# A change to a kernel

A Trainium2 kernel in raw Bass. Each change is traced through the code before it is run; then its result is given, and at the end why.

## The inputs

From the reference program:

~~~python
D_MODEL = 2048
BATCH = 1
SEQ = 256
DEPTH = 1
HEAD_DIM = 128
N_HEADS_DSA = 8
N_HEADS_MOBA = 8
KV_LATENT = 256
IDX_HEADS = 16
IDX_DIM = 64
DSA_TOPK_MAX = 256
MOBA_BLOCK = 256
MOBA_TOPK_MAX = 3
N_MEM = 256
N_HEADS_MEM = 4
D_FF = -(-8 * D_MODEL // (3 * 256)) * 256
ATTN_Q_BLOCK = 128
MOBA_Q_BLOCK = 64
DSA_WIDTH = N_HEADS_DSA * HEAD_DIM
MOBA_WIDTH = N_HEADS_MOBA * HEAD_DIM
MEM_WIDTH = N_HEADS_MEM * HEAD_DIM
SPLIT_SIZES = (DSA_WIDTH, KV_LATENT, IDX_HEADS * IDX_DIM, IDX_DIM, IDX_HEADS,
               MOBA_WIDTH, MOBA_WIDTH, MOBA_WIDTH, D_MODEL, D_MODEL)
IN_WIDTH = sum(SPLIT_SIZES)
ALPHA = (2.0 * DEPTH) ** 0.25
BETA = (8.0 * DEPTH) ** -0.25
LN_EPS = 1e-5
CHUNK = 64
Q_BLOCK = 128
N_HEADS = 4
BRANCH_W = N_HEADS * HEAD_DIM
N_BRANCH = 3
LEFT_CHUNKS = 8
BAND = (LEFT_CHUNKS + 1) * CHUNK
MAX_REL = 128
N_REL = 2 * MAX_REL + 1
QKVG_COLS = N_BRANCH * 4 * BRANCH_W
IN_COLS = QKVG_COLS + N_HEADS + N_BRANCH * D_MODEL
EPS = 1e-6
NEG = -1e30
def setup_inputs(seed=0):
    out = dict(first_inputs(seed))
    for name, value in second_inputs(seed + 1).items():
        if name != "x":
            out[name + "_2"] = value
    return out
def setup_inputs(seed=0):
    import zlib
    import numpy as np
    out = dict(_drawn_inputs(seed))
    spreads = {}
    factors = {'b_gate': 8.0,
     'kv_norm_g': 8.0,
     'idx_k_norm_g': 8.0,
     'idx_k_norm_b': 8.0,
     'norm_g_2': 7.067,
     'b_f_2': 64.0,
     'b_gate_2': 8.0,
     'qk_norm_g_2': 8.0}
    for name, (base, spread) in spreads.items():
        noise = np.random.default_rng([zlib.crc32(name.encode()), seed]).standard_normal(out[name].shape)
        drawn = base * np.exp(spread * noise) if base else spread * noise
        out[name] = __import__('jax').numpy.asarray(drawn.astype(out[name].dtype))
    for name, factor in factors.items():
        out[name] = (out[name] * factor).astype(out[name].dtype)
    return out
~~~

## The kernel

This version passes the check below. Parts that the changes do not touch are left out, as marked.

~~~python
from contextlib import ExitStack, contextmanager
import concourse.bass as bass
from concourse import mybir
F32 = mybir.dt.float32
F32R = mybir.dt.float32r
ACT = mybir.ActivationFunctionType
ALU = mybir.AluOpType
AX = mybir.AxisListType
ds = bass.ds
P = 128
S = 256
R = S // P
D = 2048
KT = D // P
HD = 128
NB = 512
GK = 2
# ... lines 18 to 26 left out
ALPHA = 2.0 ** 0.25
# ... lines 28 to 46 left out
LN_FILL = (3, 6, 3, 4, 5)
# ... lines 48 to 63 left out
class Counts:
    def __init__(self, engine, per):
        self.engine, self.per, self.local, self.loop_at = engine, per, {}, None
        self.base = {name: 1 for names in TOKENS.values() for name in names}
    def value(self, name, back=0):
        fixed = self.base.get(name, 0) + self.local.get(name, 0) - back
        if self.loop_at is None:
            return fixed
        i, key = self.loop_at
        step = self.per.get((key, name), 0)
        assert fixed > 0 or step == 0 or self.per.get("counting"), (key, name, fixed)
        return fixed + i * step if step else fixed
    def next(self, name, n=1):
        self.local[name] = self.local.get(name, 0) + n
        return self.value(name)
    def mark(self, mark, name):
        self.per[("mark", mark)] = self.value(name)
    def at(self, mark):
        return self.per.get(("mark", mark), 1)
# ... lines 83 to 100 left out
def two_blocks(nc, a, out, per):
    ctx = ExitStack()
    with ctx:
        def sb(name, shape, dt=F32):
            return ctx.enter_context(nc.sbuf_tensor("b_" + name, shape, dt))
        sems = {}
        def sem(name):
            if name not in sems:
                sems[name] = ctx.enter_context(nc.semaphore("s_" + name))
            return sems[name]
# ... lines 111 to 113 left out
        x_hi = sb("x_hi", [P, KT, S], F32R)
        x_lo = sb("x_lo", [P, KT, S], F32R)
        vec_a = sb("vec_a", [P, D])
        vec_b = sb("vec_b", [P, D])
        ident = sb("ident", [P, P])
# ... lines 119 to 122 left out
        nat = sb("nat", [P, R, NB])
# ... lines 124 to 136 left out
        stats = sb("stats", [P, R, 4, 6])
        mv = sb("mv", [P, R, 2])
        sd = sb("sd", [P, R * 4])
        rstd = sb("rstd", [P, R * 4])
# ... lines 141 to 143 left out
        mem_max = sb("mem_max", [P, H_MEM, R])
        mem_sum = sb("mem_sum", [P, H_MEM, R])
# ... lines 146 to 152 stand in the diff
        (qi_st, relu_s, score, lat_nat, lat_t, kidx2, kidx_t, w_uk_st, bias_d, bias_m, w_idx, kv_g,
         ik_g, ik_b) = shared(
# ... lines 155 to 175 left out
        g_col = sb("g_col", [P, KT], F32)
# ... lines 177 to 185 left out
        x_res = sb("x_res", [P, R, D])
# ... lines 187 to 198 left out
        ps = ctx.enter_context(nc.psum_tensor("b_ps", [P, 8, NB], F32))
        ACC, TP, SC, AUX, PT, OT = 0, 2, 4, 5, 6, 7
        MEM_SC, MEM_PT = (SC, AUX, PT, OT), (TP, TP + 1, SC, AUX)
# ... lines 202 to 207 stand in the diff
            return x.rearrange("p a n -> p (a n)")
        def width(g):
            return FIRST_W if isinstance(g, int) and 1 <= g // (KT // GK) < 2 else NB
        @block.sync
        def _(sp):
# ... lines 213 to 229 left out
            def x_chunk(n):
                cols = slice(n * NB, (n + 1) * NB)
# ... lines 232 to 296 left out
        def _(pool):
            c = Counts("pool", per)
            def load(dst, src, name, **how):
                pool.dma_start(dst, src, **how).then_inc(sem(name), 16)
            def rows(v):
                return v.partition_broadcast(P)
            pool.memset(ident[:, :], 0.0).then_inc(sem("pool_step"), 1)
            pool.wait_ge(sem("pool_step"), c.next("pool_step"))
            pool.affine_select(out=ident[:, :], in_=ident[:, :], compare_op=ALU.not_equal, fill=1.0,
                               base=0, pattern=[[-1, P]], channel_multiplier=1).then_inc(sem("ident"), 1)
# ... lines 307 to 309 left out
            pool.memset(ones[:, :], 1.0).then_inc(sem("pool_step"), 1)
            pool.wait_ge(sem("pool_step"), c.next("pool_step"))
            pool.memset(causal[:, :], 0.0).then_inc(sem("pool_step"), 1)
            pool.wait_ge(sem("pool_step"), c.next("pool_step"))
            pool.memset(strict_t[:, :], 0.0).then_inc(sem("pool_step"), 1)
            pool.wait_ge(sem("pool_step"), c.next("pool_step"))
            pool.memset(lower[:, :], 1.0).then_inc(sem("pool_step"), 1)
            pool.wait_ge(sem("pool_step"), c.next("pool_step"))
            pool.iota(bias_m[:, 0:P], pattern=[[1, P]], base=0, channel_multiplier=-1,
                      allow_small_or_imprecise_dtypes=True).then_inc(sem("pool_step"), 1)
            pool.wait_ge(sem("pool_step"), c.next("pool_step"))
            pool.iota(bias_m[:, P:CW], pattern=[[1, S]], base=-P, channel_multiplier=-1,
                      allow_small_or_imprecise_dtypes=True).then_inc(sem("pool_step"), 1)
            pool.wait_ge(sem("pool_step"), c.next("pool_step"))
# ... lines 324 to 326 left out
                    .then_inc(sem("pool_step"), 1)
                pool.wait_ge(sem("pool_step"), c.next("pool_step"))
                pool.affine_select(out=bias_m[:, lo:hi], in_=bias_m[:, lo:hi], compare_op=ALU.is_ge,
                                   fill=NEG, base=t * P, pattern=[[-1, hi - lo]], channel_multiplier=1)\
                    .then_inc(sem("pool_step"), 1)
                pool.wait_ge(sem("pool_step"), c.next("pool_step"))
# ... lines 333 to 335 left out
                    .then_inc(sem("pool_step"), 1)
                pool.wait_ge(sem("pool_step"), c.next("pool_step"))
            pool.affine_select(out=lower[:, :], in_=lower[:, :], compare_op=ALU.is_ge, fill=0.0,
                               base=0, pattern=[[-1, P]], channel_multiplier=1).then_inc(sem("pool_step"), 1)
            pool.wait_ge(sem("pool_step"), c.next("pool_step"))
            pool.memset(score[:, :], 0.0).then_inc(sem("const"), 1)
            side = S - 1 - MAX_REL
            row = gate_b[0:H_B2, 0, 0:2 * S - 1]
# ... lines 344 to 346 left out
                pool.tensor_copy(edge, row[:, at:at + 1].to_broadcast([H_B2, side])).then_inc(sem("pool_step"), 1)
                pool.wait_ge(sem("pool_step"), c.next("pool_step"))
            load(ext, row, "ext")
            pool.wait_ge(sem("tp_free"), c.at("q_idx"))
# ... lines 351 to 367 left out
            def stage_heads(name, n, q_src, v_src):
                with c.loop(pool, name, n) as i:
                    pool.wait_ge(sem("s_done"), i + c.at(name + "s"))
                    pool.tensor_copy(q_st[:, :], flat(q_src[:, ds(i, 1), :])).then_inc(sem("q_staged"), 1)
                    pool.wait_ge(sem("o_done"), i + c.at(name + "o"))
                    pool.tensor_copy(v_st[:, :, :], v_src[:, :, ds(i * HD, HD)]).then_inc(sem("v_staged"), 1)
            def merge(name, merged, gate, tiles):
                with c.loop(pool, name, D // NB) as i:
                    cols = ds(i * NB, NB)
                    for r in range(R):
                        pool.wait_ge(sem(f"tile_out{r}"), i + tiles + 1)
# ... lines 379 to 382 left out
            pool.wait_ge(sem("s_done"), H_MOBA + c.at("mobas"))
# ... lines 384 to 386 left out
            pool.wait_ge(sem("tile_out1"), c.at("merged"))
            load(vec_a[:, :], rows(a["ln_g"][0, :]), "vec")
            load(vec_b[:, :], rows(a["ln_b"][0, :]), "vec")
            pool.wait_ge(sem("tp_free"), c.at("fed"))
# ... lines 391 to 396 stand in the diff
            load(wf[:, :, :], a["w_in_2"][:, C_F:C_F + H_B2].rearrange("(t p) n -> p t n", p=P), "small2")
            pool.memset(upto[:, :, :], 1.0).then_inc(sem("pool_step"), 1)
            pool.wait_ge(sem("pool_step"), c.next("pool_step"))
            for t in range(R):
# ... lines 401 to 427 stand in the diff
            load(vec_a[:, :], rows(a["b_gate_2"][0, 0:D]), "vec")
            pool.wait_ge(sem("ext"), 32)
            for n in range(3):
                pool.wait_ge(sem("tp_free"), c.at(f"q2_{n}"))
                pool.wait_ge(sem("tile_out1"), c.at(f"v2_{n}"))
                stage_heads(f"branch{n}", H_B2, q2_t if n < 2 else k2_t, v2)
                if n < 2:
                    pool.wait_ge(sem("tile_out1"), c.at(f"gates2_{n}"))
                    load(vec_a[:, :], rows(a["b_gate_2"][0, (n + 1) * D:(n + 2) * D]), "vec")
                if n == 0:
                    pool.wait_ge(sem("s_read"), c.at("forget"))
                    pool.wait_ge(sem("tile_out1"), c.at("ups0") + 4)
# ... lines 440 to 449 left out
        def _(pe):
            c = Counts("pe", per)
            mm, T = nc.tensor.matmul, nc.tensor.transpose
# ... lines 453 to 509 left out
                pe.wait_ge(sem("tp_free"), c.value("tp_free"))
# ... lines 511 to 516 left out
                            ins.then_inc(sem("tp_done"), 1)
# ... lines 518 to 523 left out
            def feed_batch(src, t):
                for kk in range(2):
                    for r in range(R):
                        ins = T(ps[:, TP + t % 2, kk * S + r * P:kk * S + (r + 1) * P],
                                src[:, r, (2 * t + kk) * P:(2 * t + kk + 1) * P], ident[:, :])
                ins.then_inc(sem("tp_done"), 1)
                c.next("tp_free")
            def keep_warm(n):
                for _ in range(n):
                    T(ps[:, OT, 0:P], ident[:, :], ident[:, :])
            def feed_weights(src, ready, **how):
                pe.wait_ge(sem("tp_free"), c.value("tp_free"))
# ... lines 536 to 542 left out
                def before(j):
                    issued = min(j + 2, KT // 2)
                    pe.wait_ge(sem("tp_free"), c.value("tp_free", issued - j - 1))
                def after(j):
                    if j + 2 < KT // 2:
                        ready(j + 2)
                        feed_batch(src, j + 2)
# ... lines 550 to 588 stand in the diff
                for r in range(R):
                    c.next(f"tile_out{r}")
# ... lines 591 to 605 left out
            def weigh(bank, col, v0, v1):
                mm(ps[:, bank, col:col + S], v0, probs_t[:, 0:S], start=True, stop=False)
                return mm(ps[:, bank, col + P:col + S], v1, probs_t[:, S:CW], start=False, stop=True)
# ... lines 609 to 616 left out
            pe.wait_ge(sem("ident"), 1)
# ... lines 618 to 632 left out
                pe.wait_ge(sem("tp_free"), c.value("tp_free"))
# ... lines 634 to 636 left out
                T(ps[:, TP, S:S + P], kidx2[:, 0, :], ident[:, :]).then_inc(sem("tp_done"), 1)
# ... lines 638 to 641 left out
                ins.then_inc(sem("tp_done"), 1)
# ... lines 643 to 725 left out
                pe.wait_ge(sem("tp_free"), c.value("tp_free", 0 if t == 0 else 1))
# ... lines 727 to 736 left out
            def fed_by(batches):
                def before(j):
                    issued = KT // 2 - len([q for q in batches if q >= j])
                    pe.wait_ge(sem("tp_free"), c.value("tp_free", issued - j - 1))
# ... lines 741 to 751 left out
                        feed_one(mem_nat, batches[j])
                return hook
# ... lines 754 to 760 stand in the diff
                        chunk_of(batches[j])
                        feed_one(x_res, batches[j])
# ... lines 763 to 766 left out
            weights(before=lambda j: pe.wait_ge(sem("tp_free"), x_fed + j + 1), hook=feed_x(FED_X[1]))
# ... lines 768 to 784 left out
                    pe.wait_ge(sem("tp_free"), c.value("tp_free"))
# ... lines 786 to 829 left out
                        pe.wait_ge(sem("tp_free"), c.value("tp_free"))
# ... lines 831 to 884 left out
                pe.wait_ge(sem("tp_free"), c.value("tp_free"))
# ... lines 886 to 925 left out
        def _(act):
            c = Counts("act", per)
            def split():
                g = c.value("hi")
                if isinstance(g, int) and g >= N_GROUPS:
                    return
                slot = (c.base.get("hi", 0) + c.local.get("hi", 0)) % SLOTS
                parts = 2 if isinstance(g, int) and (width(g) == FIRST_W or G_UV <= g < G_UV + H_DSA * HD // NB) else 1
                act.wait_ge(sem(f"landed{slot}"), c.next(f"landed{slot}", 16 * parts))
                used = c.value("hi", SLOTS - 1)
                if some(used):
                    act.wait_ge(sem("w_used"), used)
                n = width(g)
                act.activation(w_hi[:, slot, :, 0:n], stage[:, slot, :, 0:n], ACT.Copy)\
                   .then_inc(sem("hi"), 1)
                c.next("hi")
# ... lines 942 to 958 left out
                        act.wait_ge(sem("tp_done"), c.value("tp_done"))
# ... lines 960 to 968 left out
            def hi_batch(dst, t, scale=None):
                act.wait_ge(sem("tp_done"), c.next("tp_done"))
                if scale is None:
                    ins = act.activation(dst, ps[:, TP + t % 2, :].rearrange("p (k s) -> p k s", k=2), ACT.Copy)
                else:
                    for k in range(2):
                        ins = act.activation(dst[:, k, :], ps[:, TP + t % 2, k * S:(k + 1) * S], ACT.Identity,
                                             scale=scale[:, 2 * t + k:2 * t + k + 1])
                ins.then_inc(sem("hi_t"), 1)
# ... lines 978 to 980 left out
            def hi_rows(t, r, scale=None):
                act.wait_ge(sem("tp_done"), c.next("tp_done"))
# ... lines 983 to 985 left out
                if scale is None:
                    ins = act.activation(dst, src, ACT.Copy)
                else:
                    for k in range(2):
# ... lines 990 to 1007 stand in the diff
                act.wait_ge(sem("var"), c.next("var"))
                act.activation(x, x, ACT.Sqrt).then_inc(sem("root"), 1)
            def exps():
                act.wait_ge(sem("nmax"), c.next("nmax"))
                c.next("s_read")
                for t, (lo, hi) in enumerate(TILE_COLS):
                    ins = act.activation(logits[:, 0, lo:hi], logits[:, 0, lo:hi], ACT.Exp,
                                         bias=nmax[:, t:t + 1], accum_out=rsum[:, t:t + 1])
                ins.then_inc(sem("exp_done"), 1)
            def probs_out(used):
                act.wait_ge(sem("t_done"), c.next("t_done"))
                act.wait_ge(sem(used), c.value(used))
                act.activation(probs_t[:, 0:CW], ps[:, PT, 0:CW], ACT.Copy).then_inc(sem("pt_ready"), 1)
            def out_hi(dst):
                act.wait_ge(sem("o_done"), c.next("o_done"))
                act.activation(dst, ps[:, OT, 0:S], ACT.Copy).then_inc(sem("oh_done"), 1)
# ... lines 1024 to 1152 left out
            def mem_exps(h):
                act.wait_ge(sem("nmax"), c.next("nmax"))
                for r in range(R):
                    ins = act.activation(mem_exp[h][:, r * S:(r + 1) * S],
                                         ps[:, MEM_SC[h], r * S:(r + 1) * S], ACT.Exp, scale=SCALE,
                                         bias=mem_max[:, h, r:r + 1], accum_out=mem_sum[:, h, r:r + 1])
# ... lines 1159 to 1184 left out
            for b in range(4):
                weights(kts=4)
# ... lines 1187 to 1193 stand in the diff
                weights()
                skip_block()
            def product_hi(i):
                hi_part(lambda t: ff_h[:, ds(i * 4 + 2 * t, 2), :], 2)
            for f0, nf in FFN_PARTS:
# ... lines 1199 to 1203 left out
                if nf == 4:
                    with c.loop(act, f"ffn_out{f0}", 3):
                        weights(kts=4 * nf)
                        skip_block()
                else:
# ... lines 1209 to 1224 stand in the diff
                    ins = act.activation(logits[:, r, :], x_res[:, r, n * NB:(n + 1) * NB], ACT.Square,
                                         accum_out=ssq[:, r * 4 + n:r * 4 + n + 1])
                    ins.then_inc(sem("squares"), 1)
                    act.wait_ge(sem("squares"), c.next("squares"))
            def log1p_exp(x, src, count):
                act.wait_ge(sem(count), c.next(count))
                act.activation(x, src, ACT.Abs).then_inc(sem("act_step"), 1)
                act.wait_ge(sem("act_step"), c.next("act_step"))
                act.activation(x, x, ACT.Exp, scale=-1.0).then_inc(sem("act_step"), 1)
                act.wait_ge(sem("act_step"), c.next("act_step"))
                act.activation(x, x, ACT.Ln, bias=1.0).then_inc(sem("ln_done"), 1)
            for n in range(3):
                def q_norm(j):
# ... lines 1238 to 1244 stand in the diff
                    weights()
                to_nat(ACT.Identity, rms)
                c.next("tp_done", 2)
# ... lines 1248 to 1306 left out
        def _(dve):
            c = Counts("dve", per)
            def split():
                g = c.value("lo_done")
                if isinstance(g, int) and g >= N_GROUPS:
                    return
                slot = (c.base.get("lo_done", 0) + c.local.get("lo_done", 0)) % SLOTS
                dve.wait_ge(sem("hi"), c.next("hi"))
                n = width(g)
                dve.tensor_tensor(w_lo[:, slot, :, 0:n], stage[:, slot, :, 0:n],
                                  w_hi[:, slot, :, 0:n].bitcast(F32), ALU.subtract).then_inc(sem("lo_done"), 1)
                c.next("lo_done")
# ... lines 1319 to 1337 left out
                    dve.wait_ge(sem("tp_done"), c.next("tp_done"))
# ... lines 1339 to 1343 left out
                    ins.then_inc(sem("tp_free"), 1)
                    c.next("tp_free")
            def lo_batch(hi, lo, t, scale=None):
                dve.wait_ge(sem("hi_t"), c.next("hi_t"))
                if scale is None:
                    ins = dve.tensor_tensor(lo, ps[:, TP + t % 2, :].rearrange("p (k s) -> p k s", k=2),
                                            hi.bitcast(F32), ALU.subtract)
                else:
                    for k in range(2):
                        ins = dve.scalar_tensor_tensor(
                            out=lo[:, k, :], in0=ps[:, TP + t % 2, k * S:(k + 1) * S],
                            scalar=scale[:, 2 * t + k:2 * t + k + 1], in1=hi[:, k, :].bitcast(F32),
                            op0=ALU.mult, op1=ALU.subtract)
                ins.then_inc(sem("tp_free"), 1)
                c.next("tp_done")
                c.next("tp_free")
# ... lines 1360 to 1363 left out
                dve.wait_ge(sem("hi_t"), c.next("hi_t"))
# ... lines 1365 to 1374 left out
                ins.then_inc(sem("tp_free"), 1)
# ... lines 1376 to 1380 left out
                dve.reciprocal(rstd[:, 0:n], sd[:, 0:n]).then_inc(sem("dve_step"), 1)
                dve.wait_ge(sem("dve_step"), c.next("dve_step"))
# ... lines 1383 to 1390 left out
                ins.then_inc(sem("dve_step"), 1)
                dve.wait_ge(sem("dve_step"), c.next("dve_step"))
# ... lines 1393 to 1395 left out
                dve.reciprocal(rinv[:, :], rsum[:, :]).then_inc(sem("dve_step"), 1)
                dve.wait_ge(sem("dve_step"), c.next("dve_step"))
# ... lines 1398 to 1407 left out
            def gates_in(gate, vec, i, by=None):
                for r in range(R):
                    tile_done(r)
                    out_, bias = gate[:, r, ds(i * NB, NB)], vec[:, ds(i * NB, NB)]
# ... lines 1412 to 1416 left out
                    ins.then_inc(sem(f"tile_out{r}"), 1)
# ... lines 1418 to 1420 left out
            def gated_at(gate, merged, cols, add):
                dve.wait_ge(sem("gate_ready"), c.next("gate_ready"))
                for r in range(R):
                    tile_done(r)
                    dst = gate if add else merged
                    dve.tensor_tensor(dst[:, r, cols], ps[:, ACC + r, :], gate[:, r, cols], ALU.mult)\
                       .then_inc(sem(f"tile_out{r}"), 1)
                    c.next(f"tile_out{r}")
            def residual(i, alpha, stat, rows=range(R)):
                cols = ds(i * NB, NB)
                for r in rows:
                    tile_done(r)
                    x = x_res[:, r, cols]
                    dve.scalar_tensor_tensor(out=x, in0=x, scalar=alpha, in1=ps[:, ACC + r, :],
# ... lines 1435 to 1443 stand in the diff
                    dve.scalar_tensor_tensor(out=x, in0=x, scalar=mv[:, r, 0:1], in1=vec_a[:, cols],
                                             op0=ALU.subtract, op1=ALU.mult).then_inc(sem("dve_step"), 1)
                    c.next("dve_step")
            def rescale(cols, rows=range(R)):
                for r in rows:
                    x = x_res[:, r, cols]
                    dve.wait_ge(sem("dve_step"), c.value("dve_step", rows[-1] - r))
                    ins = dve.scalar_tensor_tensor(out=x, in0=x, scalar=rstd[:, r:r + 1], in1=vec_b[:, cols],
# ... lines 1452 to 1491 stand in the diff
                        split()
                    c.next("w_used")
                    if 1 < j < KT // GK - 2:
                        lo_batch(x_hi[:, 2 * j + 4:2 * j + 6, :], x_lo[:, 2 * j + 4:2 * j + 6, :], j + 2, scale)
            def norm_root(vecs):
                for r in range(R):
                    dve.bn_aggr(mv[:, r, :], flat(stats[:, r, :, :])).then_inc(sem("dve_step"), 1)
                    dve.wait_ge(sem("dve_step"), c.next("dve_step"))
                dve.wait_ge(sem("vec"), vecs)
# ... lines 1501 to 1504 left out
                dve.reciprocal(rstd[:, 0:R], sd[:, 0:R]).then_inc(sem("norm_ready"), 1)
                dve.wait_ge(sem("norm_ready"), c.next("norm_ready"))
                rescale(slice(0, NB // 2)).then_inc(sem("chunk"), 1)
            def norm_chunk(n):
                cols = slice(NB // 2, NB) if n == 0 else slice(NB, 2 * NB)
                centre(cols)
                rescale(cols).then_inc(sem("chunk"), 1)
# ... lines 1512 to 1537 left out
                dve.reciprocal(rstd[:, 0:n], sd[:, 0:n]).then_inc(sem("dve_step"), 1)
                dve.wait_ge(sem("dve_step"), c.next("dve_step"))
# ... lines 1540 to 1542 left out
                    dve.bn_stats(stats[:, r, 0, :], kidx2[:, r, 0:IDX_D]).then_inc(sem("dve_step"), 1)
                    dve.wait_ge(sem("dve_step"), c.next("dve_step"))
                    dve.bn_aggr(mv[:, r, :], stats[:, r, 0, :]).then_inc(sem("dve_step"), 1)
                    dve.wait_ge(sem("dve_step"), c.next("dve_step"))
# ... lines 1547 to 1550 left out
                        .then_inc(sem("dve_step"), 1)
                    dve.wait_ge(sem("dve_step"), c.next("dve_step"))
                    dve.tensor_reduce(ssq[:, r:r + 1], aux_a[:, 0:LAT], AX.X, ALU.add).then_inc(sem("dve_step"), 1)
                    dve.wait_ge(sem("dve_step"), c.next("dve_step"))
# ... lines 1555 to 1561 left out
                                             op0=ALU.subtract, op1=ALU.mult).then_inc(sem("dve_step"), 1)
                    dve.wait_ge(sem("dve_step"), c.next("dve_step"))
                    dve.scalar_tensor_tensor(out=x, in0=x, scalar=rstd[:, r:r + 1], in1=ik_b[:, :],
                                             op0=ALU.mult, op1=ALU.add).then_inc(sem("dve_step"), 1)
                    dve.wait_ge(sem("dve_step"), c.next("dve_step"))
# ... lines 1567 to 1598 left out
                dve.wait_ge(sem("tp_done"), c.next("tp_done"))
                dve.tensor_copy(kidx_t[:, :], ps[:, TP, 0:S]).then_inc(sem("tp_free"), 1)
# ... lines 1601 to 1771 left out
            for b in range(4):
                weights(kts=4)
                if b < 3:
# ... lines 1775 to 1781 stand in the diff
                weights()
                for r in range(R):
                    tile_done(r)
                    dve.wait_ge(sem(f"tile_out{r}"), c.value(f"tile_out{r}"))
                    if r == 0:
                        dve.wait_ge(sem("tp_done"), c.value("tp_done"))
                    dve.tensor_tensor(nat[:, r, :], ps[:, ACC + r, :], silu_g[:, r, :], ALU.mult)\
                       .then_inc(sem(f"tile_out{r}"), 1)
# ... lines 1790 to 1793 left out
            for f0, nf in FFN_PARTS:
                hidden(feeding=f0 == 0)
                with c.loop(dve, f"ffn_in{f0}", nf - 1) as i:
                    hidden(hook=lambda j: product_lo(i) if j == 0 else None)
                alpha = ALPHA if f0 == 0 else 1.0
                stat = f0 == FFN_PARTS[-1][0]
                weights(kts=4 * nf, hook=lambda j: product_lo(nf - 1) if j == 0 else None)
                residual(0, alpha, stat)
                if nf == 4:
                    with c.loop(dve, f"ffn_out{f0}", 3) as i:
                        weights(kts=4 * nf)
                        residual(i + 1, alpha, stat)
                else:
                    for b in range(1, 4):
                        weights(kts=4 * nf)
# ... lines 1809 to 1815 stand in the diff
            def head_norm(j):
                if n == 2 or j != 0:
                    return
                for r in range(R):
                    dve.wait_ge(sem(f"tile_out{r}"), c.value(f"tile_out{r}"))
                    dve.tensor_tensor(aux_b[:, :], nat[:, r, :], nat[:, r, :], ALU.mult).then_inc(sem("dve_step"), 1)
# ... lines 1822 to 1827 left out
                for r in range(R):
                    x = nat[:, r, :].rearrange("p (h d) -> p h d", h=4)
                    by = rstd[:, r * 4:(r + 1) * 4].unsqueeze(2).to_broadcast([P, 4, HD])
                    ins = dve.tensor_tensor(x, x, by, ALU.mult)
# ... lines 1832 to 1838 stand in the diff
                       .then_inc(sem("dve_step"), 1)
                    dve.wait_ge(sem("dve_step"), c.next("dve_step"))
                    dve.tensor_scalar(rms[:, :], mv[:, :, 0], 1.0 / D, EPS, ALU.mult, ALU.add)\
                       .then_inc(sem("var"), 1)
                    dve.wait_ge(sem("root"), c.next("root"))
                    dve.reciprocal(rms[:, :], rms[:, :]).then_inc(sem("rms_ready"), 1)
# ... lines 1845 to 2023 left out
~~~

## The check

Each version is built for the chip and then run in the instruction-level simulator with its race detector on. The run must end, and the outputs must be finite and agree with the reference within bounds. A version can fail by a data race, a semaphore race, a deadlock, NaN or inf, wrong values, a read of memory that it has not written, or a refusal by the build. The simulator fills memory that was never written with NaN and refuses most reads of bytes that still belong to an earlier tile.

## Change 1, to the kernel above

~~~diff
--- before.py
+++ after.py
@@ -146,7 +146,10 @@
         mem_inv = sb("mem_inv", [P, H_MEM, R])
         rsum = sb("rsum", [P, R])
         rinv = sb("rinv", [P, R])
-        sb("align", [P, 112])
+        shift = sb("shift", [P, R])
+        ln_gc = sb("ln_gc", [P, 2, KT])
+        ln_bc = sb("ln_bc", [P, 2, KT])
+        sb("align", [P, 112 - R - 4 * KT])
         def shared(*shapes):
             with ExitStack() as own:
                 return [own.enter_context(nc.sbuf_tensor("b_" + n, s, t)) for n, s, t in shapes]
@@ -202,6 +205,10 @@
         mem_exp = (logits[:, 0, :], logits[:, 1, :], nat[:, 0, :], nat[:, 1, :])
         mem_pt = (probs_t[:, :], aux_a[:, :], aux_b[:, :], silu_g[:, 0, :])
         mem_out = [ps[:, bank, 0:S] for bank in (PT, OT, TP, TP + 1)]
+        def bank_of(t, normed):
+            return (SC, PT)[t - 2] if normed and t in (2, 3) else TP + t % 2
+        def columns(t):
+            return [slice(2 * t + k, 2 * t + k + 1) for k in range(2)]
         ext = nc.dram_tensor("rel_ext", [H_B2, 2 * S - 1], F32).ap()
         block = ctx.enter_context(nc.Block())
         def flat(x):
@@ -391,6 +398,11 @@
             load(mem_nat[:, :, :], a["mem"].rearrange("(r p) n -> p r n", p=P), "mem")
             load(g_col[:, :], a["norm_g"].rearrange("(t p) -> p t", p=P), "small2",
                  allow_slow_non_contiguous=True)
+            for m in (1, 2):
+                load(ln_gc[:, m - 1, :], a["ln_g"][m, :].rearrange("(t p) -> p t", p=P), "small2",
+                     allow_slow_non_contiguous=True)
+                load(ln_bc[:, m - 1, :], a["ln_b"][m, :].rearrange("(t p) -> p t", p=P), "small2",
+                     allow_slow_non_contiguous=True)
             load(qk_g[:, :], a["qk_norm_g"].rearrange("n p -> p n"), "small2",
                  allow_slow_non_contiguous=True)
             load(bf_v[:, :], rows(a["b_f"]), "small2")
@@ -401,27 +413,46 @@
                 pool.affine_select(out=upto[:, t, :], in_=upto[:, t, :], compare_op=ALU.is_ge, fill=0.0,
                                    base=-t * P, pattern=[[1, S]], channel_multiplier=-1).then_inc(sem("pool_step"), 1)
                 pool.wait_ge(sem("pool_step"), c.next("pool_step"))
+            pool.wait_ge(sem("small2"), 128)
+            for v in (ln_gc, ln_bc):
+                pool.tensor_tensor(v[:, 1, :], v[:, 1, :], g_col[:, :], ALU.mult).then_inc(sem("ln_cols"), 1)
+            def centre_scale(n, r):
+                x = x_res[:, r, n * NB:(n + 1) * NB]
+                pool.tensor_scalar(x, x, mv[:, r, 0:1], rstd[:, r:r + 1], ALU.subtract, ALU.mult)\
+                    .then_inc(sem("pool_step"), 1)
+                c.next("pool_step")
+            def weigh(n, r):
+                cols = slice(n * NB, (n + 1) * NB)
+                x = x_res[:, r, cols]
+                pool.tensor_tensor(x, x, vec_a[:, cols], ALU.mult).then_inc(sem("pool_step"), 1)
+                pool.wait_ge(sem("pool_step"), c.next("pool_step"))
+                return pool.tensor_tensor(x, x, vec_b[:, cols], ALU.add)
             for m in range(3):
-                pool.wait_ge(sem("norm_ready"), m + 1)
-                for n in (2, 3):
-                    cols = slice(n * NB, (n + 1) * NB)
+                if m == 0:
+                    pool.wait_ge(sem("norm_ready"), 1)
+                    for n in (2, 3):
+                        for r in range(R):
+                            centre_scale(n, r)
+                        for r in range(R):
+                            pool.wait_ge(sem("pool_step"), c.value("pool_step"))
+                            ins = weigh(n, r)
+                        ins.then_inc(sem("late_chunk"), 1)
+                    pool.wait_ge(sem("chunk"), 3)
+                else:
+                    pool.wait_ge(sem("norm_ready"), 2 * m)
+                    for n in (2, 3):
+                        centre_scale(n, 0)
+                    for n in (2, 3):
+                        pool.wait_ge(sem("pool_step"), c.value("pool_step"))
+                        weigh(n, 0)
+                        pool.wait_ge(sem("scaled"), 3 * m - 3 + n)
+                        weigh(n, 1).then_inc(sem("late_chunk"), 1)
+                    pool.wait_ge(sem("tp_done"), c.at(f"turned{m}"))
                     for r in range(R):
-                        x = x_res[:, r, cols]
-                        pool.tensor_scalar(x, x, mv[:, r, 0:1], rstd[:, r:r + 1], ALU.subtract, ALU.mult)\
-                            .then_inc(sem("pool_step"), 1)
-                        c.next("pool_step")
-                    for r in range(R):
-                        x = x_res[:, r, cols]
-                        pool.wait_ge(sem("pool_step"), c.value("pool_step", 1))
-                        pool.tensor_tensor(x, x, vec_a[:, cols], ALU.mult).then_inc(sem("pool_step"), 1)
-                        c.next("pool_step")
-                    for r in range(R):
-                        x = x_res[:, r, cols]
-                        pool.wait_ge(sem("pool_step"), c.value("pool_step", 1 - r))
-                        ins = pool.tensor_tensor(x, x, vec_b[:, cols], ALU.add)
+                        ins = weigh(1, r)
                     ins.then_inc(sem("late_chunk"), 1)
-                pool.wait_ge(sem("chunk"), 3 * (m + 1))
-                pool.wait_ge(sem("late_chunk"), 2 * (m + 1))
+                    pool.wait_ge(sem("chunk"), 3 + 4 * m)
+                pool.wait_ge(sem("late_chunk"), (2, 5, 8)[m])
                 if m < 2:
                     load(vec_a[:, :], rows(a["ln_g"][m + 1, :]), "vec")
                     load(vec_b[:, :], rows(a["ln_b"][m + 1, :]), "vec")
@@ -550,39 +581,44 @@
                     if last:
                         last(j)
                 weights(before=before, hook=after, **how)
-            def normed(m):
+            def first_normed():
                 def by_chunk(t):
                     if t < 3:
-                        pe.wait_ge(sem("chunk"), 3 * m + t + 1)
+                        pe.wait_ge(sem("chunk"), t + 1)
                     elif t in (4, 6):
-                        pe.wait_ge(sem("late_chunk"), 2 * m + t // 2 - 1)
+                        pe.wait_ge(sem("late_chunk"), t // 2 - 1)
                 return by_chunk
             def feed_normed(m, hook=None):
-                chunk_of = normed(m)
                 fed = c.value("tp_free")
                 pe.wait_ge(sem("tp_free"), fed)
+                def turn_rows(t, r):
+                    for kk in range(2):
+                        ins = T(ps[:, bank_of(t, True), kk * S + r * P:kk * S + (r + 1) * P],
+                                x_res[:, r, (2 * t + kk) * P:(2 * t + kk + 1) * P], ident[:, :])
+                    return ins
                 def rows_ready(r, i):
                     if i == 0:
                         keep_warm(LN_FILL[2 * r])
-                        pe.wait_ge(sem("chunk"), 3 * m + r + 1)
                         for t in range(2):
-                            for kk in range(2):
-                                ins = T(ps[:, TP + t, kk * S + r * P:kk * S + (r + 1) * P],
-                                        x_res[:, r, (2 * t + kk) * P:(2 * t + kk + 1) * P], ident[:, :])
-                            ins.then_inc(sem("tp_done"), 1)
+                            pe.wait_ge(sem("chunk"), 4 * m + 2 * r + t)
+                            turn_rows(t, r).then_inc(sem("tp_done"), 1)
                         c.next("tp_free", 2)
+                        if r == 1:
+                            pe.wait_ge(sem("scaled"), 3 * m - 2)
+                            for t in (2, 3):
+                                for row in range(R):
+                                    ins = turn_rows(t, row)
+                                ins.then_inc(sem("tp_done"), 1)
+                            c.next("tp_free", 2)
                         keep_warm(LN_FILL[2 * r + 1])
                     pe.wait_ge(sem("tp_free"), fed + 2 * r + i + 1)
                 two_groups(0, True, False, x_hi, x_lo, ready=rows_ready)
-                for t in (2, 3):
-                    chunk_of(t)
-                    feed_batch(x_res, t)
-                keep_warm(LN_FILL[4])
                 for j in range(2, KT // GK):
                     pe.wait_ge(sem("tp_free"), fed + 4 + j - 1)
                     group(j * GK, False, j == KT // GK - 1, x_hi, x_lo)
                     if j + 2 < KT // GK:
-                        chunk_of(j + 2)
+                        if j % 2 == 0:
+                            pe.wait_ge(sem("late_chunk"), 3 * m - 1 + j // 2)
                         feed_batch(x_res, j + 2)
                     if hook:
                         hook(j)
@@ -754,7 +790,7 @@
             for b in range(2):
                 weights(hook=feed_mem(FED_MEM[b]))
             x_fed = c.value("tp_free")
-            chunk_of = normed(0)
+            chunk_of = first_normed()
             def feed_x(batches):
                 def hook(j):
                     if j in batches:
@@ -990,18 +1026,39 @@
                         ins = act.activation(dst[:, k, :], src[:, k, :], ACT.Identity,
                                              scale=scale[:, 2 * t + k:2 * t + k + 1])
                 ins.then_inc(sem("hi_t"), 1)
-            def feed_normed(scale=None, hook=None):
+            def feed_normed(m, scale=None, hook=None):
+                def scaled(n, r):
+                    x = x_res[:, r, n * NB:(n + 1) * NB]
+                    return act.activation(x, x, ACT.Identity, bias=shift[:, r:r + 1], scale=rstd[:, r:r + 1])
                 for r in range(R):
                     root(sd[:, r:r + 1])
+                    if r == 1:
+                        scaled(1, 0)
+                        act.wait_ge(sem("norm_ready"), 1 + 2 * m)
+                        scaled(1, 1).then_inc(sem("scaled"), 1)
+                    else:
+                        act.wait_ge(sem("norm_ready"), 2 * m)
                     for t in range(2):
                         hi_rows(t, r, scale)
-                    split()
+                    if r == 0:
+                        split()
+                scaled(2, 1).then_inc(sem("scaled"), 1)
+                act.wait_ge(sem("ln_cols"), 2)
+                for t in (2, 3):
+                    act.wait_ge(sem("tp_done"), c.next("tp_done"))
+                    for k, at in enumerate(columns(t)):
+                        ins = act.activation(x_hi[:, 2 * t + k, :], ps[:, bank_of(t, True), k * S:(k + 1) * S],
+                                             ACT.Identity, bias=ln_bc[:, m - 1, at], scale=ln_gc[:, m - 1, at])
+                    ins.then_inc(sem("hi_t"), 1)
+                c.mark(f"turned{m}", "tp_done")
+                split()
+                scaled(3, 1).then_inc(sem("scaled"), 1)
                 for j in range(KT // GK):
                     if 0 < j < KT // GK - 1:
                         split()
                     c.next("w_used")
-                    for t in (2, 3) if j == 0 else (j + 2,) if 1 < j < KT // GK - 2 else ():
-                        hi_batch(x_hi[:, 2 * t:2 * t + 2, :], t, scale)
+                    if 1 < j < KT // GK - 2:
+                        hi_batch(x_hi[:, 2 * j + 4:2 * j + 6, :], j + 2, scale)
                     if hook:
                         hook(j)
             def root(x):
@@ -1187,7 +1244,7 @@
                 skip_block()
             def hidden(feeding=False, hook=None):
                 if feeding:
-                    feed_normed()
+                    feed_normed(1)
                 else:
                     weights(hook=hook)
                 evac(lambda r: silu_g[:, r, :], ACT.Silu, nat_free=False)
@@ -1209,16 +1266,16 @@
                     for b in range(3):
                         weights(kts=4 * nf)
                         skip_block()
-            act.wait_ge(sem("small2"), 64)
+            act.wait_ge(sem("small2"), 128)
             act.activation(wf2[:, :, 0:H_B2], wf[:, :, :], ACT.Copy).then_inc(sem("wf_hi"), 1)
             def squares(j):
                 if j % 2 == 0:
                     return
-                n = j // 2
-                if n < 2:
-                    act.wait_ge(sem("chunk"), 3 * 2 + n + 2)
-                else:
-                    act.wait_ge(sem("late_chunk"), 2 * 2 + n - 1)
+                n = (0, 2, 3, 1)[j // 2]
+                if n == 0:
+                    act.wait_ge(sem("chunk"), 11)
+                else:
+                    act.wait_ge(sem("late_chunk"), 5 + j // 2)
                 if n == 0:
                     act.wait_ge(sem("t_done"), c.value("t_done"))
                 for r in range(R):
@@ -1238,7 +1295,7 @@
                     if n < 2 and j == 0:
                         root(sd[:, :])
                 if n == 0:
-                    feed_normed(g_col, squares)
+                    feed_normed(2, g_col, squares)
                     root(rms[:, :])
                     act.wait_ge(sem("rms_ready"), 1)
                 else:
@@ -1435,9 +1492,12 @@
                                              op0=ALU.mult, op1=ALU.add).then_inc(sem(f"tile_out{r}"), 1)
                     c.next(f"tile_out{r}")
                     if stat:
-                        dve.wait_ge(sem(f"tile_out{r}"), c.value(f"tile_out{r}"))
-                        dve.bn_stats(flat(stats[:, r, ds(i, 1), :]), x_res[:, r, cols]).then_inc(sem("dve_step"), 1)
-                        dve.wait_ge(sem("dve_step"), c.next("dve_step"))
+                        statistics(i, r)
+            def statistics(i, r):
+                cols = ds(i * NB, NB)
+                dve.wait_ge(sem(f"tile_out{r}"), c.value(f"tile_out{r}"))
+                dve.bn_stats(flat(stats[:, r, ds(i, 1), :]), x_res[:, r, cols]).then_inc(sem("dve_step"), 1)
+                dve.wait_ge(sem("dve_step"), c.next("dve_step"))
             def centre(cols, rows=range(R)):
                 for r in rows:
                     x = x_res[:, r, cols]
@@ -1452,40 +1512,53 @@
                                                    op0=ALU.mult, op1=ALU.add)
                 return ins
             def rows_normed(r, vecs):
-                cols = slice(0, NB)
                 dve.bn_aggr(mv[:, r, :], flat(stats[:, r, :, :])).then_inc(sem("dve_step"), 1)
                 dve.wait_ge(sem("dve_step"), c.next("dve_step"))
                 dve.tensor_scalar(sd[:, r:r + 1], mv[:, r, 1:2], 1.0, LN_EPS, ALU.mult, ALU.add)\
                     .then_inc(sem("var"), 1)
                 if r == 0:
                     dve.wait_ge(sem("vec"), vecs)
-                centre(cols, (r,))
+                centre(slice(0, NB), (r,))
                 dve.wait_ge(sem("root"), c.next("root"))
-                done = "dve_step" if r == 0 else "norm_ready"
-                dve.reciprocal(rstd[:, r:r + 1], sd[:, r:r + 1]).then_inc(sem(done), 1)
-                dve.wait_ge(sem(done), c.next(done))
-                if r == 1:
-                    dve.wait_ge(sem("dve_step"), c.value("dve_step"))
-                x = x_res[:, r, cols]
-                dve.scalar_tensor_tensor(out=x, in0=x, scalar=rstd[:, r:r + 1], in1=vec_b[:, cols],
-                                         op0=ALU.mult, op1=ALU.add).then_inc(sem("chunk"), 1)
-            def norm_and_feed(i, alpha, vecs, scale=None):
+                dve.reciprocal(rstd[:, r:r + 1], sd[:, r:r + 1]).then_inc(sem("dve_step"), 1)
+                dve.wait_ge(sem("dve_step"), c.next("dve_step"))
+                dve.tensor_scalar(shift[:, r:r + 1], mv[:, r, 0:1], rstd[:, r:r + 1], -1.0, ALU.mult, ALU.mult)\
+                    .then_inc(sem("norm_ready"), 1)
+                c.next("norm_ready")
+                for h in range(2):
+                    cols = slice(h * NB // 2, (h + 1) * NB // 2)
+                    x = x_res[:, r, cols]
+                    dve.scalar_tensor_tensor(out=x, in0=x, scalar=rstd[:, r:r + 1], in1=vec_b[:, cols],
+                                             op0=ALU.mult, op1=ALU.add).then_inc(sem("chunk"), 1)
+            def scaled_batch(m, t):
+                bank = bank_of(t, True)
+                for k, at in enumerate(columns(t)):
+                    dve.tensor_scalar(nat[:, t - 2, k * S:(k + 1) * S], ps[:, bank, k * S:(k + 1) * S],
+                                      ln_gc[:, m - 1, at], ln_bc[:, m - 1, at], ALU.mult, ALU.add)\
+                        .then_inc(sem("dve_step"), 1)
+                    c.next("dve_step")
+                dve.wait_ge(sem("dve_step"), c.value("dve_step"))
+                dve.wait_ge(sem("hi_t"), c.next("hi_t"))
+                dve.tensor_tensor(x_lo[:, 2 * t:2 * t + 2, :], nat[:, t - 2, :].rearrange("p (k s) -> p k s", k=2),
+                                  x_hi[:, 2 * t:2 * t + 2, :].bitcast(F32), ALU.subtract)\
+                    .then_inc(sem("tp_free"), 1)
+                c.next("tp_done")
+                c.next("tp_free")
+            def norm_and_feed(m, i, alpha, vecs, scale=None):
                 residual(i, alpha, True, (0,))
                 rows_normed(0, vecs)
-                residual(i, alpha, True, (1,))
+                residual(i, alpha, False, (1,))
                 for t in range(2):
                     lo_rows(t, 0, scale)
+                statistics(i, 1)
                 rows_normed(1, vecs)
-                second = slice(NB, 2 * NB)
-                centre(second, (0,))
-                rescale(second, (0,))
                 for t in range(2):
                     lo_rows(t, 1, scale)
-                centre(second, (1,))
-                rescale(second, (1,)).then_inc(sem("chunk"), 1)
                 split()
+                dve.wait_ge(sem("ln_cols"), 2)
                 for t in (2, 3):
-                    lo_batch(x_hi[:, 2 * t:2 * t + 2, :], x_lo[:, 2 * t:2 * t + 2, :], t, scale)
+                    dve.wait_ge(sem("tp_done"), c.value("tp_done") + 1)
+                    scaled_batch(m, t)
                 split()
                 for j in range(KT // GK):
                     if 0 < j < KT // GK - 1:
@@ -1775,7 +1848,7 @@
                     residual(b, ALPHA, True)
             def hidden(feeding=False, hook=None):
                 if feeding:
-                    norm_and_feed(3, ALPHA, 96)
+                    norm_and_feed(1, 3, ALPHA, 96)
                 else:
                     weights(hook=hook)
                 skip_block()
@@ -1809,7 +1882,7 @@
                         if b < 3:
                             residual(b, alpha, stat)
             def forget_weights():
-                dve.wait_ge(sem("small2"), 64)
+                dve.wait_ge(sem("small2"), 128)
                 dve.wait_ge(sem("wf_hi"), 1)
                 dve.tensor_tensor(wf2[:, :, H_B2:], wf[:, :, :], wf2[:, :, 0:H_B2].bitcast(F32), ALU.subtract)\
                    .then_inc(sem("wf_split"), 1)
@@ -1832,7 +1905,7 @@
                 ins.then_inc(sem("nat_ready"), 1)
             for n in range(3):
                 if n == 0:
-                    norm_and_feed(3, 1.0, 128, g_col)
+                    norm_and_feed(2, 3, 1.0, 128, g_col)
                     forget_weights()
                     dve.wait_ge(sem("squares"), 8)
                     dve.tensor_reduce(mv[:, :, 0], ssq[:, :].rearrange("p (r n) -> p r n", r=R), AX.X, ALU.add)\
~~~

### Trace

1. The hunks, in order.
 - Buffers: `align` gives up R + 4·KT words to `shift` [P,2], `ln_gc` and `ln_bc` [P,2,16]; the total per partition is 2 + 32 + 32 + 46 = 112 words.
 - `bank_of` sends batches 2 and 3 to SC = 4 and PT = 6; `columns` picks scale columns.
 - Pool loads: four more `small2` DMAs; the waits on 64 become 128.
 - Pool norm: the two column vectors are multiplied by `g_col` (`ln_cols`); m = 0 is rewritten; for m = 1, 2 the Pool handles row 0 of chunks 2, 3, weighs row 1, and later weighs chunk 1.
 - PE: `first_normed`, and a new `feed_normed` with `chunk`, `scaled` and `late_chunk` waits.
 - ACT: `scaled`, batches 2 and 3 with bias and scale, the mark `turned{m}`, and new indices in `squares`.
 - DVE: `statistics` split out, `rows_normed` in halves, `scaled_batch`, `norm_and_feed`; centring and rescaling of chunk 1 are removed.

2. Space and `small2`. 2 + 32 + 32 + 46 = 112 words replace 112, so the bytes balance. Four old loads gave 64; four more give 128. The Pool waits 128 before it signals `ln_cols`, so every `ln_gc`, `ln_bc` and `g_col` byte has landed before its use. The Pool products have SBUF operands only. ACT and DVE wait `ln_cols` 2 before reading the columns.

3. `chunk`. m = 0 gives 3. For m = 1 DVE adds two per row. PE waits `4 * m + 2 * r + t`: 4, 5, 6, 7; for m = 2: 8, 9, 10, 11. The Pool waits `3 + 4 * m`, 7 and 11; `squares` waits 11 for n = 0. All agree.

4. `norm_ready`. m = 0 gives 1; the rows give 2, 3, then 4, 5. ACT waits `2 * m` (2, 4) and `1 + 2 * m` (3, 5); the Pool waits 2 and 4 before reading row 0's `mv` and `rstd`. `shift` is written by the very instruction that increments, after a wait on `dve_step` for `rstd`. Its bias form is x·rstd − mean·rstd, which is right.

5. `scaled`. Three per m: chunk 1, then row 1 of chunks 2 and 3. PE waits `3 * m - 2` = 1, 4; the Pool waits `3 * m - 3 + n` = 2, 3, then 5, 6. `scaled(1, 0)` carries no increment, but the next ACT instruction does, and the Trainium skill's PSUM page calls the ScalarE queue strict FIFO. The counts hold.

6. `late_chunk`. m = 0 gives 2; m = 1 gives 3 (chunk 2), 4 (chunk 3), 5 (chunk 1); m = 2 gives 6, 7, 8. PE at j = 2 waits 3m, that is 3 and 6; at j = 4 it waits 4 and 7. `squares` takes n = 2, 3, 1 with 6, 7, 8. No count is off.

7. `tp_free` in PE. Four row batches take fed+1 to fed+4, batches 2 and 3 take fed+5 and fed+6. j = 2 waits fed+5, j = 3 fed+6, j = 4 fed+7. Batch 4 re-enters TP after fed+3 was passed; batch 6 goes in after fed+7. Deadlock question: the Pool's `weigh(1, r)` waits on transposes 2 and 3, which need `scaled` 1, which needs DVE's row 1. PE's waits 3 and 4 come from Pool work before that wait. ACT marks `turned{m}` right after its counted wait on batch 3. No cycle.

8. Values. Batches 2 and 3 are turned before weighting, so ACT and DVE apply `ln_gc`, `ln_bc` per partition; for m = 2 both carry `g_col`. `x_lo` is the DVE value less `x_hi`. `nat` is written as scratch and read back after a `dve_step` wait. Consistent.

9. Bank access in `scaled_batch`. The removed `lo_batch` for t = 2, 3 began with `dve.wait_ge(sem("hi_t"), ...)` before touching PSUM. The new code waits `tp_done` and then reads `ps[:, bank, k * S:(k + 1) * S]`; `hi_t` is awaited only afterwards. ACT waits the same `tp_done` value and reads the same SC or PT bank in `act.activation(x_hi[:, 2 * t + k, :], ps[:, bank_of(t, True), ...`. Nothing orders the two. The Trainium skill's PSUM page states that ScalarE and VectorE on one bank and quadrant at once raise a collision, read against read included. This is a bank conflict between ACT and DVE, for t = 2 and t = 3 and both m, if the detector counts reads.

10. Who reads chunk 1 of `x_res` after the Pool's late weighing? Previously DVE did `centre(second, ...)` and `rescale(second, ...)` itself. Now the Pool does `ins = weigh(1, r)` after `tp_done` reaches `turned1`, with `late_chunk` going to 5. In the first FFN part DVE then runs `residual(i + 1, alpha, stat)` or `residual(b, alpha, stat)` with index 1, which reads and rewrites `x_res[:, r, 512:1024]`.

11. Is that pair ordered? `residual` calls `tile_done(r)`, which follows PE. PE's waits on the Pool for m = 1 are `late_chunk` 3 and 4, both incremented before `weigh(1, r)` is issued, so the chain covers chunks 2 and 3 and not chunk 1. ACT waits on `late_chunk` only in `squares`, which belongs to m = 2. After `late_chunk` 5 the Pool reloads `vec_a` and `vec_b`; DVE waits for that at `dve.wait_ge(sem("vec"), vecs)` with 128, in `rows_normed(0, ...)` after the last FFN part's `residual(3, ...)`. The first `residual(1, ...)` comes well before. The unchanged hidden lines were written when `late_chunk` stopped at 4 for m = 1, so no wait for 5 is to be expected there. Pool's write and DVE's read-write are therefore unordered on every schedule, however far apart in time they fall.

12. For m = 2 the same chunk is covered: `squares` on ACT waits 8 for n = 1, and DVE waits `squares` 8. The vector reload after m = 1 is safe, since the Pool waits `late_chunk` 5 first.

13. Weighing. Counts, space and values hold. Two places lack an order: the ACT and DVE reads of banks SC and PT, met first, and Pool's weighing of chunk 1 against DVE's first-part residual on the same bytes. Both fall in one class, and the second does not depend on whether reads of one bank count as a conflict. The forecast is a data race.

Verdict before the run: it fails with a data race (chance of passing: 12 in 100).

### Result

The version failed with a data race.

~~~text
PsumBankConflict: PSUM bank conflict (core 0): DVE READ(b_ps) and the earlier Activation READ(b_ps) both use PSUM bank 4, partitions 0-31, and nothing orders them: the earlier instruction is Activation instruction #443 and engine DVE is only synchronized with Activation instructions through #440.
Prior Instruction I-11681 : ACT Activation out=[dt.float32r@b_x_hi_set+1280:[[4096, 128], [1, 256]]] in=[dt.float32@b_ps_set+2304:[[4096, 128], [1, 256]], dt.float32@b_ln_bc_set+5:[[32, 128], [1, 1]], dt.float32@b_ln_gc_set+5:[[32, 128], [1, 1]], 0] func=ActivationFunctionType.Identity  update:S[s_hi_t]++1
Current Instruction I-14584 : DVE TensorScalarPtr wait:S[s_tp_done]>=59 out=[dt.float32@b_nat_set:[[1024, 128], [1, 256]]] in=[dt.float32@b_ps_set+2048:[[4096, 128], [1, 256]], dt.float32@b_ln_gc_set+4:[[32, 128], [1, 1]], dt.float32@b_ln_bc_set+4:[[32, 128], [1, 1]]] op0=AluOpType.mult reverse0=False op1=AluOpType.add reverse1=False apply_transpose=False is_tensor_scalar_addr=False is_scalar_tensor_tensor=False is_tensor_tensor_scan=False negate_second_output=False  update:S[s_dve_step]++1
~~~

## Trying a fix

Step 9 found this: in `scaled_batch`, DVE reads bank 4 (SC) after `tp_done` 59, synchronized only through Activation #440, while #443 reads that bank and signals `hi_t`. The repair must await `hi_t` before reading. Step 11's unordered chunk 1 needs DVE to await `late_chunk` 5.

~~~diff
--- before.py
+++ after.py
@@ -1533,4 +1533,5 @@
             def scaled_batch(m, t):
                 bank = bank_of(t, True)
+                dve.wait_ge(sem("hi_t"), c.next("hi_t"))
                 for k, at in enumerate(columns(t)):
                     dve.tensor_scalar(nat[:, t - 2, k * S:(k + 1) * S], ps[:, bank, k * S:(k + 1) * S],
@@ -1539,5 +1540,4 @@
                     c.next("dve_step")
                 dve.wait_ge(sem("dve_step"), c.value("dve_step"))
-                dve.wait_ge(sem("hi_t"), c.next("hi_t"))
                 dve.tensor_tensor(x_lo[:, 2 * t:2 * t + 2, :], nat[:, t - 2, :].rearrange("p (k s) -> p k s", k=2),
                                   x_hi[:, 2 * t:2 * t + 2, :].bitcast(F32), ALU.subtract)\
@@ -1850,4 +1850,5 @@
                 if feeding:
                     norm_and_feed(1, 3, ALPHA, 96)
+                    dve.wait_ge(sem("late_chunk"), 5)
                 else:
                     weights(hook=hook)
~~~

The `hi_t` wait is moved, so its count stays, and both batches read PSUM on DVE only after ACT has finished with the bank. The Pool's fifth `late_chunk` needs transposes that DVE has already consumed, so the new wait closes no cycle, and the Pool itself awaits 5 before any sixth increment. Hidden readers of `nat`, SC or PT could still reveal another race, but the printed counts agree, so a pass is likelier than not. Chance of passing: 77 in 100.

The patched version passed the check.

The run confirms that awaiting `hi_t` before the `dve.tensor_scalar` reads clears the conflict (the patched version was not run on a chip). It does not test the `late_chunk` hunk alone. The patch cures the fault and gives up the overlap of ACT and DVE on one bank, which was the fault itself. The `late_chunk` wait stands right after `norm_and_feed(1, ...)`, earlier than the first `residual(1, ...)` needs; the `tp_done` wait before `scaled_batch` is now redundant.

## Why change 1 failed

The deciding rule, in the message and on the Trainium skill's PSUM page, is that two engines on one bank and quadrant need an order, reads and disjoint columns included. The replaced `lo_batch` supplied it by taking `hi_t` first.

A chip would be harmed whenever the reads overlap: that page reports the collision error and mostly wrong data for ScalarE and VectorE reads. This kernel's chip run: not run.

The trace in hindsight. Step 9 decided it. Its doubt, "if the detector counts reads", is settled: the message names READ against READ.

Recounted and sound: `chunk` 4 to 7 and 8 to 11, `scaled` 1 to 6, `late_chunk` 3 to 8, `tp_free` fed+5 to fed+7, 128 for `small2`.

Steps 10 and 11 name a second race, Pool's `weigh(1, r)` against DVE's `residual`. The patched version lacks it: `dve.wait_ge(sem("late_chunk"), 5)` follows `norm_and_feed(1, 3, ALPHA, 96)` and so precedes every FFN residual. That this race would fail alone is likely, but not run; step 11 partly rested on left-out lines.

To carry over. When a change makes a second engine read or write a PSUM bank that another engine also accesses in the same quadrant, check that a chain of waits, direct or through other engines, orders the two accesses one way or the other; a shared wait on the producer does not. When work on a buffer moves to another engine, check the old owner's next access to it.
